# A change to a kernel

A Trainium2 kernel in raw Bass. Each change is traced through the code before it is run; then its result is given, and at the end why.

## The inputs

From the reference program:

~~~python
D_MODEL = 1024
BATCH = 1
SEQ = 256
DEPTH = 2
HEAD_DIM = 64
N_MIX_HEADS = 12
SWA_KV_HEADS = 3
SWA_WINDOW = 128
DIL_GROUPS = ((128, 1), (512, 4), (2048, 16))
DIL_HEADS = 4
MAX_DIL = 16
N_MEM = 256
MEM_HEADS = 4
BLOCK = 128
N_BUCKETS = 32
MAX_DISTANCE = 2048
D_FF = 3584
N_EXPERTS = 8
TOP_K = 2
EPS = 1e-5
NEG = -1e30
SWA_IN = N_MIX_HEADS * HEAD_DIM + 2 * SWA_KV_HEADS * HEAD_DIM + MEM_HEADS * HEAD_DIM
DIL_IN = len(DIL_GROUPS) * 3 * DIL_HEADS * HEAD_DIM + MEM_HEADS * HEAD_DIM
SWA_CAT = N_MIX_HEADS * HEAD_DIM + MEM_HEADS * HEAD_DIM
DIL_CAT = DIL_HEADS * HEAD_DIM + MEM_HEADS * HEAD_DIM
kernel_name = "hybrid_swa_sink_dilated_moe_trunk"
_drawn_inputs = setup_inputs
def setup_inputs(seed: int = 0) -> dict:
    key = jax.random.key(seed)
    ks = iter(jax.random.split(key, 32))
    f32 = jnp.float32
    n_even, n_odd = (DEPTH + 1) // 2, DEPTH // 2
    def nrm(shape, scale):
        return jax.random.normal(next(ks), shape, f32) * scale
    def gain(shape):
        return 1.0 + nrm(shape, 0.02)
    d = D_MODEL
    return {
        "x": nrm((BATCH, SEQ, d), 1.0),
        "mem": nrm((BATCH, N_MEM, d), 1.0),
        "rel_bias_table": nrm((N_BUCKETS, N_MIX_HEADS), 0.2),
        "mem_norm": gain((d,)),
        "norm_mix": gain((DEPTH, d)),
        "norm_ffn": gain((DEPTH, d)),
        "final_norm": gain((d,)),
        "swa_w_in": nrm((n_even, d, SWA_IN), d ** -0.5),
        "swa_sinks": nrm((n_even, N_MIX_HEADS), 0.5),
        "swa_w_mem_kv": nrm((n_even, d, 2 * MEM_HEADS * HEAD_DIM), d ** -0.5),
        "swa_w_out": nrm((n_even, SWA_CAT, d), SWA_CAT ** -0.5),
        "dil_w_in": nrm((n_odd, d, DIL_IN), d ** -0.5),
        "dil_w_mem_kv": nrm((n_odd, d, 2 * MEM_HEADS * HEAD_DIM), d ** -0.5),
        "dil_w_out": nrm((n_odd, DIL_CAT, d), DIL_CAT ** -0.5),
        "ffn_gate": nrm((n_even, d, D_FF), d ** -0.5),
        "ffn_up": nrm((n_even, d, D_FF), d ** -0.5),
        "ffn_down": nrm((n_even, D_FF, d), D_FF ** -0.5),
        "router": nrm((n_odd, d, N_EXPERTS), d ** -0.5),
        "moe_gate": nrm((n_odd, N_EXPERTS, d, D_FF), d ** -0.5),
        "moe_up": nrm((n_odd, N_EXPERTS, d, D_FF), d ** -0.5),
        "moe_down": nrm((n_odd, N_EXPERTS, D_FF, d), D_FF ** -0.5),
    }
def setup_inputs(seed=0):
    import zlib
    import numpy as np
    out = dict(_drawn_inputs(seed))
    spreads = {}
    factors = {'mem_norm': 6.672,
     'norm_mix': 5.164,
     'final_norm': 7.513,
     'swa_sinks': 6.37,
     'norm_ffn': 3.579}
    for name, (base, spread) in spreads.items():
        noise = np.random.default_rng([zlib.crc32(name.encode()), seed]).standard_normal(out[name].shape)
        drawn = base * np.exp(spread * noise) if base else spread * noise
        out[name] = __import__('jax').numpy.asarray(drawn.astype(out[name].dtype))
    for name, factor in factors.items():
        out[name] = (out[name] * factor).astype(out[name].dtype)
    return out
~~~

## The kernel

This version passes the check below. Parts that the changes do not touch are left out, as marked.

~~~python
from contextlib import ExitStack
import numpy as np
import concourse.bass as bass
from concourse import mybir
F32 = mybir.dt.float32
F32R = mybir.dt.float32r
I32 = mybir.dt.int32
ACT = mybir.ActivationFunctionType
ALU = mybir.AluOpType
AX = mybir.AxisListType
P = 128
D = 1024
SEQ = 256
TILES = SEQ // P
KT = D // P
DFF = 3584
FCH = 512
STEPS = DFF // FCH
FT = FCH // P
NE = 8
HD = 64
NH = 12
MH = 4
ITEMS = NH + MH
# ... lines 25 to 27 left out
RAW = 6
CUT = 3
UNIT = 2048
SWA_IN = 1408
DIL_IN = 2560
MAX_OVER = (2 * SEQ) // (P + 1)
JOBS = NE + MAX_OVER
COLS = JOBS + 1
RLEN = 3 * P
CHUNKS = (
    [("mk0", 512, 8, 0), ("mk1", 512, 8, 0)]
    + [("si", min(512, SWA_IN - o), 8, o) for o in range(0, SWA_IN, 512)]
    + [("so", 512, 8, o) for o in range(0, D, 512)]
    + [("di", 512, 8, o) for o in range(0, DIL_IN, 512)]
    + [("do", 512, 4, o) for o in range(0, D, 512)]
# ... lines 43 to 45 left out
    first, n, ffn = [], 0, None
    for name, _, rows, _ in CHUNKS:
# ... lines 48 to 52 left out
FIRST, FFN0, MOE0 = plan_units()
C_SI, C_SO, C_DI, C_DO = 2, 5, 7, 12
ACT_EV = [sum(CHUNKS[i][0] not in ("so", "do") for i in range(c + 1)) for c in range(len(CHUNKS))]
DVE_EV = [sum(2 if CHUNKS[i][0] in ("so", "do") else 1 for i in range(c + 1)) for c in range(len(CHUNKS))]
TR_BANKS = [4, 4, 4, 4, 4, 2, 4]
TR0 = [sum(TR_BANKS[:i]) for i in range(len(TR_BANKS) + 1)]
T_MEM, T_MIX0, T_CAT0, T_FFN0, T_MIX1, T_CAT1, T_ROUTE = range(7)
XT_FREE = [0, FIRST[C_SI], FIRST[C_SO], FFN0, FIRST[C_DI], FIRST[C_DO]]
# ... lines 61 to 86 left out
def wait(eng, sem, value):
    if not isinstance(value, int) or value > 0:
        eng.wait_ge(sem, value)
def free(ap, *dims):
    return bass.AP(ap.tensor, ap.offset, [list(ap.ap[0])] + [list(d) for d in dims])
def trunk(nc, x, mem, rel_bias_table, mem_norm, norm_mix, norm_ffn, final_norm, swa_w_in, swa_sinks,
# ... lines 93 to 102 left out
    gains = [mem_norm, norm_mix[0, :], norm_ffn[0, :], norm_mix[1, :], norm_ffn[1, :], final_norm]
    bias_rows = [nc.dram_tensor(f"bias_rows_{i}", (NH, RLEN), F32, kind="Internal").ap() for i in range(2)]
    ctx = ExitStack()
    with ctx:
        def sb(name, shape, dt=F32, scope=ctx):
            return scope.enter_context(nc.sbuf_tensor(name, shape, dt))
        def sem(name):
            return ctx.enter_context(nc.semaphore(name))
        raw = sb("raw", [P, RAW, UNIT])
        whi = sb("whi", [P, CUT, UNIT], F32R)
        wlo = sb("wlo", [P, CUT, UNIT], F32R)
        h = sb("h", [P, TILES, D])
        hn = sb("hn", [P, TILES, D])
        xhi = sb("xhi", [P, KT, SEQ], F32R)
        xlo = sb("xlo", [P, KT, SEQ], F32R)
        gain = sb("gain", [P, 2, D])
        memkv = sb("memkv", [P, 2, TILES, 512])
# ... lines 120 to 122 left out
        ident, anti, before, ones, iota = (mats[:, i * P:(i + 1) * P] for i in range(5))
        tri, eps, expert_no = mats[:, 640:704], mats[:, 704:705], mats[:, 705:713]
        ssq, std, rstd = stats[:, 0:12], stats[:, 16:28], stats[:, 32:44]
        with ExitStack() as mix:
            proj = sb("proj", [P, TILES, DIL_IN], scope=mix)
            bias = sb("bias", [P, NH, SEQ], scope=mix)
            qk = sb("qk", [HD, 2, 512], scope=mix)
            probs = sb("probs", [P, 2, 512], scope=mix)
            probsT = sb("probsT", [P, 2, 512], scope=mix)
            oraw = sb("oraw", [P, TILES, ITEMS, HD], scope=mix)
            sm = sb("sm", [P, 512], scope=mix)
        with ExitStack() as glu:
# ... lines 135 to 148 left out
            rt = sb("rt", [P, 1024], scope=glu)
            rw = sb("rw", [P, KT, NE], scope=glu)
            pos = sb("pos", [P, TILES, COLS], scope=glu)
# ... lines 152 to 157 stand in the diff
        xtf = memkv[:, :, :, :].rearrange("p l t c -> p (l t c)").rearrange("p (k t) -> p k t", k=KT)
        ps = ctx.enter_context(nc.psum_tensor("ps", [P, 8, 512], F32))
# ... lines 160 to 166 stand in the diff
            sem("table_one"), sem("rows_mm"), sem("rows_sb"), sem("rows_out"), sem("bias_in"))
        sq_done, std_done, rstd_done, hn_done = sem("sq_done"), sem("std_done"), sem("rstd_done"), sem("hn_done")
        tr_done, xhi_ready, xlo_ready = sem("tr_done"), sem("xhi_ready"), sem("xlo_ready")
        chunk_done, ev_act, ev_dve, y0_done = sem("chunk_done"), sem("ev_act"), sem("ev_dve"), sem("y0_done")
        qkT_done, qk_ready, s_done, nmr_done, nm_ready = (
            sem("qkT_done"), sem("qk_ready"), sem("s_done"), sem("nmr_done"), sem("nm_ready"))
        p_ready, pT_done, pT_ready, o_done, o_out = (
            sem("p_ready"), sem("pT_done"), sem("pT_ready"), sem("o_done"), sem("o_out"))
        fexp_in, fexp_out, cat_done = sem("fexp_in"), sem("fexp_out"), sem("cat_done")
        dve_chain = sem("dve_chain")
# ... lines 177 to 183 left out
        pick_ready, gx_done, put_done, gxhi, gxlo, put_out, put_now = (
            sem("pick_ready"), sem("gx_done"), sem("put_done"), sem("gxhi"), sem("gxlo"), sem("put_out"),
            sem("put_now"))
        yhi_ready, ylo_ready, sc_done, h_added = sem("yhi_ready"), sem("ylo_ready"), sem("sc_done"), sem("h_added")
# ... lines 188 to 199 left out
        B_U, B_G, B_Y = (0, 1), (2, 3), ((4, 5), (6, 7))
        B_X, B_PUT, B_SC = (6, 7), 3, (1, 3, 6, 7)
# ... lines 202 to 217 left out
        def _(sp):
            for t in range(TILES):
                sp.dma_start(hn[:, t, :], mem[0, t * P:(t + 1) * P, :]).then_inc(mem_in[t], 16)
            def load(c, rounds, src):
                wait(sp, lo_ready, c + RAW * rounds - RAW + 1)
                dst = raw[:, c % RAW, 0:span(c)].rearrange("p (k f) -> p k f", k=src.shape[-2])
                sp.dma_start(dst, src).then_inc(raw_full[c % RAW], 16)
            def load_chunks(lo, hi):
                for k in range(lo, hi):
                    name, width, rows_, off = CHUNKS[k]
                    for i in range(rows_ // 4):
# ... lines 229 to 234 stand in the diff
            with sp.Fori(1, STEPS) as s:
                for i in range(4):
                    load(FFN0 - 2 + i, s, ffn_in[i // 2][:, i % 2 * 4:i % 2 * 4 + 4, bass.ds(s * FCH, FCH)])
# ... lines 238 to 263 left out
            for t in range(TILES):
                sp.wait_ge(hn_done, 2 * 5 + t + 1)
                sp.dma_start(out[0, t * P:(t + 1) * P, :], hn[:, t, :]).then_inc(out_done, 16)
            sp.wait_ge(out_done, 16 * TILES)
        @block.gpsimd
        def _(pool):
            def load_gain(k):
                if k >= 2:
                    pool.wait_ge(hn_done, 2 * (k - 2) + 2)
# ... lines 273 to 280 stand in the diff
            pool.dma_start(bias_rows[0], rows[0:NH, 0, :]).then_inc(rows_out, 16)
            for g in range(3):
                pool.dma_start(bias_rows[1][4 * g:4 * g + 4, :], rows[0:4, 1 + g, :]).then_inc(rows_out, 16)
            pool.wait_ge(rows_out, 64)
# ... lines 285 to 299 left out
        def _(act):
# ... lines 301 to 307 left out
            def cut_upto(n):
                while nxt[0] < n:
                    cut(nxt[0], 0)
                    nxt[0] += 1
# ... lines 312 to 315 left out
            def norm_root(k, t, src):
                wait(act, sq_done, 2 * k + t)
                act.activation(squares[:, :], src[:, t, :], ACT.Square,
                               accum_out=ssq[:, 2 * k + t:2 * k + t + 1]).then_inc(sq_done, 1)
                act.wait_ge(sq_done, 2 * k + t + 1)
# ... lines 321 to 327 stand in the diff
            def chunk_out(c, dst):
                cut_upto(FIRST[c] + CHUNKS[c][2] // 4 + 2)
                act.wait_ge(chunk_done, c + 1)
                act.activation(dst, ps[:, 4 + 2 * (c % 2), 0:CHUNKS[c][1]], ACT.Copy).then_inc(ev_act, 1)
            def attention(layer):
                base = ITEMS * layer
                for n in range(ITEMS + 1):
                    if n < ITEMS:
                        act.wait_ge(qkT_done, base + n + 1)
                        wait(act, s_done, base + n - 1)
                        act.activation(qk[:, n % 2, :], ps[0:HD, 0, :], ACT.Copy).then_inc(qk_ready, 1)
# ... lines 339 to 369 left out
            for t in range(TILES):
                xT_hi(T_MEM, t)
                cut_upto(t + 1)
            act.wait_ge(x_in, 16)
# ... lines 374 to 389 stand in the diff
                xT_hi(T_CAT0, t)
            preload(ACT.Sqrt)
            cut_upto(FFN0 + 1)
            for t in range(TILES):
                act.wait_ge(ev_dve, DVE_EV[C_SO + 1] - 1 + t)
# ... lines 395 to 422 left out
            for c in range(C_DI, C_DO):
                chunk_out(c, proj[:, 0, CHUNKS[c][3]:CHUNKS[c][3] + CHUNKS[c][1]])
            attention(1)
# ... lines 426 to 435 stand in the diff
                    act.activation(part(xtf, half, t), four(b), ACT.Copy).then_inc(xtf_ready, 1)
            for t in range(TILES):
                act.wait_ge(hn_done, 9 + t)
                act.activation(nhi[:, t, :], hn[:, t, :], ACT.Copy).then_inc(nhi_ready, 1)
            preload(ACT.Exp)
            cut_upto(MOE0 + 3)
# ... lines 442 to 451 stand in the diff
            def y_hi(prev):
                act.wait_ge(units_done, prev * FFN_UNITS + FFN_UNITS + MOE0)
# ... lines 454 to 466 stand in the diff
                    y_hi(prev)
                    for i in range(2, 6):
                        cut(MOE0 + i, r)
                glu_silu(0, r + EV_MOE, units_done, r * 6 + MOE0 + 4)
                if not first:
                    act.wait_ge(sc_done, 4 * prev + 4)
                act.wait_ge(put_out, 2 * job + 2)
                act.activation(put[:, :], put_next[:, :], ACT.Copy).then_inc(put_now, 1)
                act.activation(gate[:, :], gate_next[:, :], ACT.Copy).then_inc(put_now, 1)
                glu_thi(0, r + EV_MOE, r * 6 + MOE0 + 4)
                with act.Fori(1, STEPS) as s:
                    rs = s + job * STEPS
                    for i in range(4):
                        cut(MOE0 + i, rs)
                    glu_silu(0, rs + EV_MOE, units_done, rs * 6 + MOE0 + 2)
# ... lines 482 to 498 stand in the diff
            nxt = [0]
            chain = [0]
            def link(ins):
                chain[0] += 1
                ins.then_inc(dve_chain, 1)
                dve.wait_ge(dve_chain, chain[0])
            def cut(c, rounds):
                dve.wait_ge(hi_ready, c + RAW * rounds + 1)
                n = span(c)
                dve.tensor_tensor(wlo[:, c % CUT, 0:n], raw[:, c % RAW, 0:n], whi[:, c % CUT, 0:n].bitcast(F32),
                                  ALU.subtract).then_inc(lo_ready, 1)
            def cut_upto(n):
                while nxt[0] < n:
                    cut(nxt[0], 0)
                    nxt[0] += 1
            def norm(k, t, src):
# ... lines 515 to 521 stand in the diff
                for b, half in token_banks(op, t):
                    dve.wait_ge(xhi_ready, TR0[op] + b + 1)
                    dve.tensor_tensor(part(xlo, half, t), four(b), part(xhi, half, t).bitcast(F32), ALU.subtract)\
                        .then_inc(xlo_ready, 1)
            def chunk_out(c, dst):
                cut_upto(FIRST[c] + CHUNKS[c][2] // 4 + 2)
                dve.wait_ge(units_done, FIRST[c] + CHUNKS[c][2] // 4)
                dve.tensor_copy(dst, ps[:, 5 + 2 * (c % 2), 0:CHUNKS[c][1]]).then_inc(ev_dve, 1)
            def chunk_add(c, t):
                cols = slice(CHUNKS[c][3], CHUNKS[c][3] + 512)
                if t == 0:
                    dve.wait_ge(chunk_done, c + 1)
                else:
                    dve.wait_ge(units_done, FIRST[c] + CHUNKS[c][2] // 4)
                dve.tensor_tensor(h[:, t, cols], h[:, t, cols], ps[:, 4 + 2 * (c % 2) + t, :], ALU.add)\
                    .then_inc(ev_dve, 1)
            nm = sm[:, 32:64].rearrange("p (q i) -> p q i", q=2)
            den = sm[:, 64:96].rearrange("p (q i) -> p q i", q=2)
            wts = sm[:, 96:128].rearrange("p (q i) -> p q i", q=2)
            def attention(layer, factors, weights):
                base = ITEMS * layer
                for n in range(1, ITEMS + 2):
                    i = n - 1
                    if i < ITEMS:
# ... lines 546 to 562 left out
                        dve.tensor_scalar(free(sm[:, 32 + i:33 + i], (16, 2)), free(sm[:, i:i + 1], (16, 2)), -0.125,
                                          None, ALU.mult).then_inc(nm_ready, 1)
                    i = n - 2
                    if 0 <= i < ITEMS:
                        dve.wait_ge(pT_done, base + i + 1)
                        wait(dve, o_done, base + i - 1)
                        w = 384 if i < NH else 512
                        dve.tensor_copy(probsT[:, i % 2, 0:w], ps[:, 1 + (base + i) % 2, 0:w]).then_inc(pT_ready, 1)
                    if n in (6, 10, 14):
                        g = (n - 6) // 4
                        dve.wait_ge(o_done, 4 * (4 * layer + g + 1))
                        dve.tensor_copy(oraw[:, :, 4 * g:4 * g + 4, :].rearrange("p q i d -> p q (i d)"),
# ... lines 575 to 583 stand in the diff
                    .then_inc(cat_done, 1)
            def factors0():
                f = sm[:, 128:152].rearrange("p (q i) -> p q i", q=2)
# ... lines 587 to 594 left out
            def weights0():
                f = sm[:, 128:152].rearrange("p (q i) -> p q i", q=2)
                es = sm[:, 152:176].rearrange("p (q i) -> p q i", q=2)
                tmp = sm[:, 200:224].rearrange("p (q i) -> p q i", q=2)
                dve.wait_ge(fexp_out, 1)
# ... lines 600 to 610 stand in the diff
                link(dve.tensor_tensor(low, nm[:, :, 0:4], nm[:, :, 4:8], ALU.min))
                link(dve.tensor_tensor(low, low, nm[:, :, 8:12], ALU.min))
                for g in range(3):
                    last = dve.tensor_tensor(f[:, :, g, :], low, nm[:, :, 4 * g:4 * g + 4], ALU.subtract)
                last.then_inc(fexp_in, 1)
            def weights1():
                f = sm[:, 128:152].rearrange("p (q g i) -> p q g i", q=2, g=3)
                tmp = sm[:, 200:224].rearrange("p (q g i) -> p q g i", q=2, g=3)
                tot = sm[:, 184:192].rearrange("p (q i) -> p q i", q=2)
                dve.wait_ge(fexp_out, 2)
                link(dve.tensor_tensor(sm[:, 200:224].rearrange("p (q i) -> p q i", q=2),
                                       sm[:, 128:152].rearrange("p (q i) -> p q i", q=2), den[:, :, 0:NH], ALU.mult))
                link(dve.tensor_tensor(tot, tmp[:, :, 0, :], tmp[:, :, 1, :], ALU.add))
# ... lines 624 to 638 stand in the diff
            def glu_tlo(t, ev):
                dve.wait_ge(thi_ready, ev + 1)
                dve.tensor_tensor(tlo[:, :, t * P:(t + 1) * P], ps[:, B_G[t], :].rearrange("p (k t) -> p k t", k=FT),
# ... lines 642 to 645 left out
            for t in range(TILES):
                xT_lo(T_MEM, t)
                cut_upto(t + 1)
# ... lines 649 to 663 stand in the diff
            for t in range(TILES):
                chunk_add(C_SO, t)
# ... lines 666 to 691 left out
            def ffn_add(t):
# ... lines 693 to 696 left out
                for b in range(2):
                    dve.tensor_tensor(h[:, t, b * 512:(b + 1) * 512], h[:, t, b * 512:(b + 1) * 512],
                                      ps[:, B_Y[t][b], :], ALU.add).then_inc(ffn_added, 1)
# ... lines 700 to 705 left out
            xT_lo(T_MIX1, 1)
            for c in range(C_DI, C_DO):
# ... lines 708 to 722 stand in the diff
            dve.memset(zero[:, :].bitcast(F32), 0.0).then_inc(zero_set, 1)
            dve.memset(pos[:, :, :], -1.0)
# ... lines 725 to 733 left out
            top, tot = rt[:, 352:354], rt[:, 354:356]
# ... lines 735 to 766 left out
            def table_of_jobs():
# ... lines 768 to 779 left out
                for t in range(TILES):
# ... lines 781 to 784 left out
                    link(dve.tensor_tensor(pr, oh3, free(comb[:, t, 0:1], (0, MAX_OVER), (1, NE)), ALU.mult))
                    link(dve.tensor_reduce(comb[:, t, NE:JOBS], pr, AX.X, ALU.add))
# ... lines 787 to 793 stand in the diff
                for t in range(TILES):
                    dve.tensor_scalar(pick[:, t, :], iota, pos[:, t, bass.ds(q, 1)], None, ALU.is_equal)\
                        .then_inc(pick_ready, 1)
            def gather_lo(q):
                for b in range(2):
                    dve.wait_ge(gxhi, 2 * q + b + 1)
                    dve.tensor_tensor(xlo[:, 4 * b:4 * b + 4, 0:P], four(B_X[b]),
                                      xhi[:, 4 * b:4 * b + 4, 0:P].bitcast(F32), ALU.subtract).then_inc(gxlo, 1)
            def y_lo(prev):
                for b in range(2):
                    dve.wait_ge(yhi_ready, 2 * prev + 1 + b)
                    dve.scalar_tensor_tensor(ylo[:, b * 512:(b + 1) * 512], ps[:, B_Y[0][b], :], gate[:, 0:1],
                                             yhi[:, b * 512:(b + 1) * 512].bitcast(F32), ALU.mult, ALU.subtract)\
                        .then_inc(ylo_ready, 1)
            def add_scattered(prev):
                for n in range(4):
                    dve.wait_ge(sc_done, 4 * prev + 1 + n)
# ... lines 811 to 817 stand in the diff
                if first:
                    table_of_jobs()
                    build_pick(1)
                    for i in range(3, 6):
                        cut(MOE0 + i, 0)
                    glu_mul(0, EV_MOE)
                else:
# ... lines 825 to 831 stand in the diff
                    add_scattered(prev)
                glu_tlo(0, r + EV_MOE)
                with dve.Fori(1, STEPS) as s:
                    rs = s + job * STEPS
                    for i in range(4):
                        cut(MOE0 + i, rs)
                    glu_mul(0, rs + EV_MOE)
# ... lines 839 to 855 stand in the diff
        def _(pe):
            def three(dst, ahi, alo, bhi, blo, start, stop):
                pe.matmul(dst, ahi, bhi, start=start, stop=False)
                pe.matmul(dst, ahi, blo, start=False, stop=False)
                return pe.matmul(dst, alo, bhi, start=False, stop=stop)
            def transpose_x(op, t):
                turned = op in (T_CAT0, T_CAT1)
                for b, half in token_banks(op, t):
                    for j in range(4):
                        kt = 4 * half + j
                        dst, src = ps[:, b, j * P:(j + 1) * P], hn[:, t, kt * P:(kt + 1) * P]
# ... lines 867 to 871 left out
            def norm_transposed(k, op, t):
                pe.wait_ge(hn_done, 2 * k + t + 1)
                transpose_x(op, t)
            def chunk(c, op=None, between=None):
                _, width, rows_, _ = CHUNKS[c]
                if c >= 2:
                    pe.wait_ge(ev_act, ACT_EV[c - 2])
                    pe.wait_ge(ev_dve, DVE_EV[c - 2])
                n_units = rows_ // 4
                if op is None:
                    order = [(i, t) for i in range(n_units) for t in range(TILES)]
                else:
                    order = [(i, t) for t in range(TILES) for i in range(n_units)]
                for step, (i, t) in enumerate(order):
                    u = FIRST[c] + i
                    pe.wait_ge(lo_ready, u + 1)
                    if op is not None:
                        pe.wait_ge(xlo_ready, TR0[op] + t * n_units + i + 1)
                    dst = ps[:, 4 + 2 * (c % 2) + t, 0:width]
                    for j in range(4):
                        kt = 4 * i + j
                        cols = slice(j * width, (j + 1) * width)
                        last = three(dst, xhi[:, kt, t * P:(t + 1) * P], xlo[:, kt, t * P:(t + 1) * P],
                                     whi[:, u % CUT, cols], wlo[:, u % CUT, cols], kt == 0, kt == 4 * n_units - 1)
                    if t == TILES - 1:
                        last.then_inc(units_done, 1)
                    elif i == n_units - 1:
                        last.then_inc(chunk_done, 1)
                    if step == 0 and between is not None:
                        between()
            def attention(layer):
                base = ITEMS * layer
                for n in range(ITEMS + 3):
# ... lines 905 to 914 left out
                    if 0 <= i < ITEMS:
# ... lines 916 to 919 left out
                        for qb in range(TILES):
                            nk = w0 if qb == 0 else SEQ
                            dst = ps[:, bank, qb * w0:qb * w0 + nk]
# ... lines 923 to 948 left out
            def in_tile(c, rounds, t, bank, half):
                for j in range(4):
                    kt = 4 * half + j
                    cols = slice(j * FCH, (j + 1) * FCH)
# ... lines 953 to 955 left out
            def unit_in(c, rounds, tiles, bank, half, first_tile_done=None):
                pe.wait_ge(lo_ready, c + RAW * rounds + 1)
                for t in range(tiles):
                    last = in_tile(c, rounds, t, bank, half)
                    if first_tile_done is not None and t == 0:
                        last.then_inc(first_tile_done, 1)
                last.then_inc(units_done, 1)
            def out_tile(c, t, half, final):
                for j in range(2):
                    ft = 2 * half + j
                    for b in range(2):
                        cols = slice(j * D + b * 512, j * D + b * 512 + 512)
# ... lines 968 to 981 left out
            def products_in(c, rounds, tiles, ev=None):
                for i in range(2):
                    unit_in(c + i, rounds, tiles, B_U, i)
                if ev is not None:
                    pe.wait_ge(tlo_ready, ev)
                unit_in(c + 2, rounds, tiles, B_G, 0)
                unit_in(c + 3, rounds, tiles, B_G, 1, g_done if tiles > 1 else None)
# ... lines 989 to 991 left out
                        pe.matmul(ps[:, B_Y[t][b], :], zero[:, 0:P], zero[:, :], start=True, stop=False)
            pe.wait_ge(const_in, 16)
# ... lines 994 to 999 stand in the diff
            for g in range(4):
                n = NH if g == 0 else 4
# ... lines 1002 to 1015 stand in the diff
            def mixed_transposed(layer, op, t):
                pe.wait_ge(cat_done, 2 * layer + t + 1)
                transpose_x(op, t)
# ... lines 1019 to 1022 left out
            for t in range(TILES):
                for i in range(2):
                    pe.wait_ge(lo_ready, FFN0 + i + 1)
# ... lines 1026 to 1044 left out
            for t in range(TILES):
                for i in range(2):
# ... lines 1047 to 1049 left out
                    if t == 1:
                        last.then_inc(units_done, 1)
# ... lines 1052 to 1055 left out
            for c in range(C_DI + 1, C_DO):
                chunk(c)
            pe.wait_ge(ev_act, ACT_EV[C_DO - 1])
# ... lines 1059 to 1066 stand in the diff
                for kt in range(KT):
                    if kt % 4 == 0:
                        pe.wait_ge(xtf_ready, 2 * t + kt // 4 + 1)
# ... lines 1070 to 1078 left out
            pe.matmul(ps[:, B_RANK, NE:2 * NE], before, sel[1], start=False, stop=True).then_inc(rank_done, 1)
            def gather(q):
                pe.wait_ge(pick_ready, 2 * q + 2)
                for kt in range(KT):
                    dst = ps[:, B_X[kt // 4], kt % 4 * P:(kt % 4 + 1) * P]
                    for n, (t, part) in enumerate([(t, part) for t in range(TILES) for part in (nhi, nlo)]):
# ... lines 1085 to 1090 stand in the diff
                for t in range(TILES):
# ... lines 1092 to 1114 stand in the diff
                with pe.Fori(1, STEPS) as s:
                    rs = s + job * STEPS
                    products_in(MOE0 - 2, rs, 1, rs + EV_MOE)
                    unit_out(MOE0 + 2, rs, 1, 0)
                    hidden_t(0, rs + EV_MOE)
# ... lines 1120 to 1126 stand in the diff
            pe.wait_ge(nlo_ready, 2)
            pe.wait_ge(zero_set, 2)
# ... lines 1129 to 1139 stand in the diff
def kernel(**inputs):
    import concourse.bacc as bacc
    from concourse.bass_utils import run_bass_kernel_spmd
# ... lines 1143 to 1152 left out
~~~

## The check

Each version is built for the chip and then run in the instruction-level simulator with its race detector on. The run must end, and the outputs must be finite and agree with the reference within bounds. A version can fail by a data race, a semaphore race, a deadlock, NaN or inf, wrong values, a read of memory that it has not written, or a refusal by the build. The simulator fills memory that was never written with NaN and refuses most reads of bytes that still belong to an earlier tile.

## Change 1, to the kernel above

~~~diff
--- before.py
+++ after.py
@@ -152,6 +152,7 @@
             comb = sb("comb", [P, TILES, COLS], scope=glu)
             jobs_i = sb("jobs_i", [1, 8], I32, scope=glu)
         with ExitStack() as early:
+            sb("under_proj", [P, TILES, DIL_IN], scope=early)
             onehot = sb("onehot", [33, 4, RLEN], scope=early)
             table = sb("table", [33, NH], scope=early)
             rows = sb("rows", [NH, 4, RLEN], scope=early)
@@ -160,7 +161,7 @@
         x_in, const_in, out_done = sem("x_in"), sem("const_in"), sem("out_done")
         mem_in = [sem("mem_in0"), sem("mem_in1")]
         onehot_in, table_in, sink_in, rw_in = sem("onehot_in"), sem("table_in"), sem("sink_in"), sem("rw_in")
-        gain_in = [sem("gain_in0"), sem("gain_in1")]
+        gain_in, x_gain_in = [sem("gain_in0"), sem("gain_in1")], sem("x_gain_in")
         raw_full = [sem(f"raw_full{i}") for i in range(RAW)]
         hi_ready, lo_ready, units_done = sem("hi_ready"), sem("lo_ready"), sem("units_done")
         table_one, rows_mm, rows_sb, rows_out, bias_in = (
@@ -229,6 +230,8 @@
                         load(FIRST[k] + i, 0, chunk_w[name][:, 4 * i:4 * i + 4, off:off + width])
             load_chunks(0, 1)
             sp.dma_start(h[:, :, :], x[0].rearrange("(t p) d -> p t d", p=P)).then_inc(x_in, 16)
+            sp.dma_start(gain[:, 1, :], bass.AP(gains[1].tensor, gains[1].offset, [[0, P], [1, D]]))\
+                .then_inc(x_gain_in, 16)
             load_chunks(1, C_DI)
             for i in range(4):
                 load(FFN0 + i, 0, ffn_in[i // 2][:, i % 2 * 4:i % 2 * 4 + 4, 0:FCH])
@@ -273,8 +276,6 @@
                 pool.dma_start(gain[:, k % 2, :], bass.AP(gains[k].tensor, gains[k].offset, [[0, P], [1, D]]))\
                     .then_inc(gain_in[k % 2], 16)
             load_gain(0)
-            pool.wait_ge(hn_done, 2)
-            load_gain(1)
             pool.dma_start(sm[:, 496:508], bass.AP(swa_sinks.tensor, swa_sinks.offset, [[0, P], [1, NH]]))\
                 .then_inc(sink_in, 16)
             pool.wait_ge(rows_sb, 4)
@@ -321,7 +322,8 @@
                 act.activation(std[:, 2 * k + t:2 * k + t + 1], ssq[:, 2 * k + t:2 * k + t + 1], ACT.Sqrt, bias=eps,
                                scale=1.0 / D).then_inc(std_done, 1)
             def xT_hi(op, t):
-                wait(act, units_done, XT_FREE[op])
+                if (op, t) != (T_MIX0, 0):
+                    wait(act, units_done, XT_FREE[op])
                 for b, half in token_banks(op, t):
                     act.wait_ge(tr_done, TR0[op] + b + 1)
                     act.activation(part(xhi, half, t), four(b), ACT.Copy).then_inc(xhi_ready, 1)
@@ -374,16 +376,17 @@
             for t in range(TILES):
                 norm_root(1, t, h)
             chunk_out(0, memkv[:, 0, 0, :])
+            act.wait_ge(chunk_done, 2)
+            xT_hi(T_MIX0, 0)
+            chunk_out(1, memkv[:, 1, 0, :])
+            xT_hi(T_MIX0, 1)
+            chunk_out(C_SI, proj[:, 0, 0:CHUNKS[C_SI][1]])
             act.wait_ge(rows_mm, 1)
             for g in range(4):
                 n = NH if g == 0 else 4
                 act.activation(rows[0:n, g, :], ps[0:n, g, 0:RLEN], ACT.Copy, scale=8.0).then_inc(rows_sb, 1)
-            chunk_out(1, memkv[:, 1, 0, :])
-            for t in range(TILES):
-                xT_hi(T_MIX0, t)
             preload(ACT.Exp)
-            act.wait_ge(rows_out, 64)
-            for c in range(C_SI, C_SO):
+            for c in range(C_SI + 1, C_SO):
                 chunk_out(c, proj[:, 0, CHUNKS[c][3]:CHUNKS[c][3] + CHUNKS[c][1]])
             attention(0)
             for t in range(TILES):
@@ -426,10 +429,11 @@
             for t in range(TILES):
                 xT_hi(T_CAT1, t)
             preload(ACT.Sqrt)
+            cut_upto(MOE0 + 1)
+            for t in range(TILES):
+                act.wait_ge(ev_dve, DVE_EV[-1] - 2 + 2 * t)
+                norm_root(4, t, h)
             cut_upto(MOE0 + 2)
-            for t in range(TILES):
-                act.wait_ge(ev_dve, DVE_EV[-1] - 1 + t)
-                norm_root(4, t, h)
             for t in range(TILES):
                 for b, half in token_banks(T_ROUTE, t):
                     act.wait_ge(tr_done, TR0[T_ROUTE] + b + 1)
@@ -442,10 +446,11 @@
             act.wait_ge(top_in, 1)
             act.activation(rt[:, 160:176], rt[:, 160:176], ACT.Exp).then_inc(top_exp, 1)
             preload(ACT.Silu)
-            def gather_out(q):
+            def gather_hi(q):
                 for b in range(2):
                     act.wait_ge(gx_done, 2 * q + b + 1)
                     act.activation(xhi[:, 4 * b:4 * b + 4, 0:P], four(B_X[b]), ACT.Copy).then_inc(gxhi, 1)
+            def gather_put(q):
                 act.wait_ge(put_done, q + 1)
                 act.activation(put_next[:, :], ps[:, B_PUT, 0:SEQ], ACT.Copy).then_inc(put_out, 1)
                 act.activation(gate_next[:, :], ps[:, B_PUT, SEQ:SEQ + 1], ACT.Copy).then_inc(put_out, 1)
@@ -454,13 +459,14 @@
                 for b in range(2):
                     act.activation(yhi[:, b * 512:(b + 1) * 512], ps[:, B_Y[0][b], :], ACT.Copy, scale=gate[:, 0:1])\
                         .then_inc(yhi_ready, 1)
-            def expert(prev=None):
+            def expert(prev=None, final=False):
                 first = prev is None
                 job = 0 if first else prev + 1
                 r = job * STEPS
                 if first:
                     for i in range(3, 6):
                         cut(MOE0 + i, 0)
+                    gather_put(0)
                 else:
                     for i in range(2):
                         cut(MOE0 + i, r)
@@ -482,17 +488,20 @@
                     for i in range(2):
                         cut(MOE0 + 4 + i, rs)
                     glu_thi(0, rs + EV_MOE, rs * 6 + MOE0 + 4)
-                gather_out(job + 1)
-            gather_out(0)
+                if not final:
+                    gather_hi(job + 1)
+                    gather_put(job + 1)
+            gather_hi(0)
             expert()
             act.wait_ge(table_ready, 1)
-            more = act.value_load(jobs_i[0:1, 0:1], min_val=NE - 1, max_val=JOBS - 1)
-            with act.Fori(0, more) as prev:
+            middle = act.value_load(jobs_i[0:1, 0:1], min_val=NE - 2, max_val=JOBS - 2)
+            with act.Fori(0, middle) as prev:
                 expert(prev)
+            expert(middle, True)
             preload(ACT.Sqrt)
-            y_hi(more)
-            for t in range(TILES):
-                act.wait_ge(h_added, 4 * more + 2 + 2 * t)
+            y_hi(middle + 1)
+            for t in range(TILES):
+                act.wait_ge(h_added, 4 * middle + 6 + 2 * t)
                 norm_root(5, t, h)
         @block.vector
         def _(dve):
@@ -515,7 +524,10 @@
                 dve.wait_ge(std_done, 2 * k + t + 1)
                 dve.reciprocal(rstd[:, 2 * k + t:2 * k + t + 1], std[:, 2 * k + t:2 * k + t + 1]).then_inc(rstd_done, 1)
                 dve.wait_ge(rstd_done, 2 * k + t + 1)
-                dve.wait_ge(gain_in[k % 2], 16 * (k // 2 + 1))
+                if k == 1:
+                    dve.wait_ge(x_gain_in, 16)
+                else:
+                    dve.wait_ge(gain_in[k % 2], 16 * (k // 2 + 1 - k % 2))
                 dve.scalar_tensor_tensor(hn[:, t, :], src[:, t, :], rstd[:, 2 * k + t:2 * k + t + 1],
                                          gain[:, k % 2, :], ALU.mult, ALU.mult).then_inc(hn_done, 1)
             def xT_lo(op, t):
@@ -575,9 +587,11 @@
                                         ps[:, 6 + g % 2, :].rearrange("p (q c) -> p q c", q=2)).then_inc(o_out, 1)
                     if n == ITEMS - 1:
                         factors()
-                weights()
+                    if n == ITEMS:
+                        weights()
+                link(dve.reciprocal(wts[:, :, NH:], den[:, :, NH:]))
+            def memory_out(layer, t, dst):
                 dve.wait_ge(o_done, 4 * (4 * layer + 4))
-            def memory_out(t, dst):
                 dve.tensor_tensor(dst.rearrange("p (i d) -> p i d", i=MH),
                                   ps[:, 7, t * SEQ:(t + 1) * SEQ].rearrange("p (i d) -> p i d", i=MH),
                                   free(sm[:, 108 + 16 * t:109 + 16 * t], (1, MH), (0, HD)), ALU.mult)\
@@ -600,11 +614,7 @@
                 link(dve.tensor_tensor(tmp, f, den[:, :, 0:NH], ALU.mult))
                 link(dve.tensor_tensor(tmp, tmp, es, ALU.add))
                 link(dve.reciprocal(tmp, tmp))
-                dve.tensor_tensor(wts[:, :, 0:NH], f, tmp, ALU.mult)
-                link(dve.reciprocal(wts[:, :, NH:], den[:, :, NH:]))
-                for t in range(TILES):
-                    dve.tensor_tensor(hn[:, t, 0:NH * HD].rearrange("p (i d) -> p i d", i=NH), oraw[:, t, 0:NH, :],
-                                      free(sm[:, 96 + 16 * t:97 + 16 * t], (1, NH), (0, HD)), ALU.mult)
+                link(dve.tensor_tensor(wts[:, :, 0:NH], f, tmp, ALU.mult))
             def factors1():
                 f = sm[:, 128:152].rearrange("p (q g i) -> p q g i", q=2, g=3)
                 low = sm[:, 176:184].rearrange("p (q i) -> p q i", q=2)
@@ -624,15 +634,8 @@
                 link(dve.tensor_tensor(tot, tot, tmp[:, :, 2, :], ALU.add))
                 link(dve.reciprocal(tot, tot))
                 for g in range(3):
-                    dve.tensor_tensor(wts[:, :, 4 * g:4 * g + 4], f[:, :, g, :], tot, ALU.mult)
-                link(dve.reciprocal(wts[:, :, NH:], den[:, :, NH:]))
-                for t in range(TILES):
-                    last = dve.tensor_tensor(oraw[:, t, 0:NH, :], oraw[:, t, 0:NH, :],
-                                             free(sm[:, 96 + 16 * t:97 + 16 * t], (1, NH), (0, HD)), ALU.mult)
+                    last = dve.tensor_tensor(wts[:, :, 4 * g:4 * g + 4], f[:, :, g, :], tot, ALU.mult)
                 link(last)
-                o = oraw[:, :, :, :].rearrange("p t i d -> p t (i d)")
-                link(dve.tensor_tensor(hn[:, :, 0:256], o[:, :, 0:256], o[:, :, 256:512], ALU.add))
-                dve.tensor_tensor(hn[:, :, 0:256], hn[:, :, 0:256], o[:, :, 512:NH * HD], ALU.add)
             def glu_mul(t, ev):
                 dve.wait_ge(silu_ready, ev + 1)
                 dve.tensor_tensor(act_h[:, t, :], ps[:, B_U[t], :], silu[:, t, :], ALU.mult).then_inc(act_ready, 1)
@@ -649,15 +652,16 @@
             for t in range(TILES):
                 norm(1, t, h)
             chunk_out(0, memkv[:, 0, 1, :])
+            xT_lo(T_MIX0, 0)
             chunk_out(1, memkv[:, 1, 1, :])
-            for t in range(TILES):
-                xT_lo(T_MIX0, t)
-            dve.wait_ge(rows_out, 64)
+            xT_lo(T_MIX0, 1)
             for c in range(C_SI, C_SO):
                 chunk_out(c, proj[:, 1, CHUNKS[c][3]:CHUNKS[c][3] + CHUNKS[c][1]])
             attention(0, factors0, weights0)
             for t in range(TILES):
-                memory_out(t, hn[:, t, NH * HD:])
+                dve.tensor_tensor(hn[:, t, 0:NH * HD].rearrange("p (i d) -> p i d", i=NH), oraw[:, t, 0:NH, :],
+                                  free(sm[:, 96 + 16 * t:97 + 16 * t], (1, NH), (0, HD)), ALU.mult)
+                memory_out(0, t, hn[:, t, NH * HD:])
             for t in range(TILES):
                 xT_lo(T_CAT0, t)
             cut_upto(FIRST[C_SO + 1] + 2)
@@ -708,15 +712,19 @@
                 chunk_out(c, proj[:, 1, CHUNKS[c][3]:CHUNKS[c][3] + CHUNKS[c][1]])
             attention(1, factors1, weights1)
             for t in range(TILES):
-                memory_out(t, hn[:, t, 256:512])
+                link(dve.tensor_tensor(oraw[:, t, 0:NH, :], oraw[:, t, 0:NH, :],
+                                       free(sm[:, 96 + 16 * t:97 + 16 * t], (1, NH), (0, HD)), ALU.mult))
+                o = oraw[:, t, :, :].rearrange("p i d -> p (i d)")
+                link(dve.tensor_tensor(hn[:, t, 0:256], o[:, 0:256], o[:, 256:512], ALU.add))
+                dve.tensor_tensor(hn[:, t, 0:256], hn[:, t, 0:256], o[:, 512:NH * HD], ALU.add)
+                memory_out(1, t, hn[:, t, 256:512])
             for t in range(TILES):
                 xT_lo(T_CAT1, t)
-            cut_upto(MOE0)
-            for t in range(TILES):
-                chunk_add(C_DO, t)
-            cut_upto(MOE0 + 1)
+            chunk_add(C_DO, 0)
             chunk_add(C_DO + 1, 0)
             norm(4, 0, h)
+            cut_upto(MOE0 + 1)
+            chunk_add(C_DO, 1)
             chunk_add(C_DO + 1, 1)
             norm(4, 1, h)
             cut_upto(MOE0 + 2)
@@ -787,7 +795,7 @@
                 link(dve.tensor_tensor(pr, oh3, free(expert_no, (0, MAX_OVER), (1, NE)), ALU.mult))
                 dve.tensor_reduce(rt[:, 570:570 + MAX_OVER], pr, AX.X, ALU.add)
                 link(dve.tensor_reduce(rt[:, 569:570], over, AX.X, ALU.add))
-                link(dve.tensor_scalar(rt[:, 568:569], rt[:, 569:570], NE - 1.0, None, ALU.add))
+                link(dve.tensor_scalar(rt[:, 568:569], rt[:, 569:570], NE - 2.0, None, ALU.add))
                 dve.tensor_copy(jobs_i[0:1, 0:2 + MAX_OVER], rt[0:1, 568:570 + MAX_OVER]).then_inc(table_ready, 1)
             def build_pick(q):
                 wait(dve, put_done, q)
@@ -811,7 +819,7 @@
                     t, b = n // 2, n % 2
                     dve.tensor_tensor(h[:, t, b * 512:(b + 1) * 512], h[:, t, b * 512:(b + 1) * 512],
                                       ps[:, B_SC[n], :], ALU.add).then_inc(h_added, 1)
-            def expert(prev=None):
+            def expert(prev=None, final=False):
                 first = prev is None
                 job = 0 if first else prev + 1
                 r = job * STEPS
@@ -825,7 +833,8 @@
                     for i in range(2):
                         cut(MOE0 + i, r)
                     y_lo(prev)
-                    build_pick(job + 1)
+                    if not final:
+                        build_pick(job + 1)
                     for i in range(2, 6):
                         cut(MOE0 + i, r)
                     glu_mul(0, r + EV_MOE)
@@ -839,17 +848,19 @@
                     for i in range(2):
                         cut(MOE0 + 4 + i, rs)
                     glu_tlo(0, rs + EV_MOE)
-                gather_lo(job + 1)
+                if not final:
+                    gather_lo(job + 1)
             cut_upto(MOE0 + 3)
             combine_gates()
             gather_lo(0)
             expert()
             dve.wait_ge(table_ready, 1)
-            more = dve.value_load(jobs_i[0:1, 0:1], min_val=NE - 1, max_val=JOBS - 1)
-            with dve.Fori(0, more) as prev:
+            middle = dve.value_load(jobs_i[0:1, 0:1], min_val=NE - 2, max_val=JOBS - 2)
+            with dve.Fori(0, middle) as prev:
                 expert(prev)
-            y_lo(more)
-            add_scattered(more)
+            expert(middle, True)
+            y_lo(middle + 1)
+            add_scattered(middle + 1)
             for t in range(TILES):
                 norm(5, t, h)
         @block.tensor
@@ -994,6 +1005,11 @@
             for t in range(TILES):
                 norm_transposed(0, T_MEM, t)
             chunk(0, T_MEM)
+            def x_transposed():
+                for t in range(TILES):
+                    norm_transposed(1, T_MIX0, t)
+            chunk(1, T_MEM, x_transposed)
+            chunk(C_SI, T_MIX0)
             pe.wait_ge(onehot_in, 16)
             pe.wait_ge(table_in, 16)
             pe.wait_ge(table_one, 1)
@@ -1002,14 +1018,9 @@
                 heads = table[:, 0:NH] if g == 0 else table[:, 4 * g - 4:4 * g]
                 last = pe.matmul(ps[0:n, g, 0:RLEN], heads, onehot[:, g, :], start=True, stop=True)
             last.then_inc(rows_mm, 1)
-            def x_transposed():
-                pe.wait_ge(rows_sb, 4)
-                for t in range(TILES):
-                    norm_transposed(1, T_MIX0, t)
-            chunk(1, None, x_transposed)
-            pe.wait_ge(xlo_ready, TR0[T_MIX0 + 1])
-            for c in range(C_SI, C_SO):
+            for c in range(C_SI + 1, C_SO):
                 chunk(c)
+            pe.wait_ge(rows_sb, 4)
             pe.wait_ge(ev_act, ACT_EV[C_SO - 1])
             pe.wait_ge(ev_dve, DVE_EV[C_SO - 1])
             attention(0)
@@ -1059,8 +1070,21 @@
             pe.wait_ge(ev_dve, DVE_EV[C_DO - 1])
             attention(1)
             mixed_transposed(1, T_CAT1, 0)
-            chunk(C_DO, T_CAT1, lambda: mixed_transposed(1, T_CAT1, 1))
-            chunk(C_DO + 1)
+            pe.wait_ge(ev_act, ACT_EV[C_DO - 1])
+            pe.wait_ge(ev_dve, DVE_EV[C_DO - 1])
+            for t in range(TILES):
+                for c in (C_DO, C_DO + 1):
+                    u = FIRST[c]
+                    pe.wait_ge(lo_ready, u + 1)
+                    pe.wait_ge(xlo_ready, TR0[T_CAT1] + t + 1)
+                    for kt in range(4):
+                        cols = slice(kt * 512, (kt + 1) * 512)
+                        last = three(ps[:, 4 + 2 * (c % 2) + t, :], xhi[:, kt, t * P:(t + 1) * P],
+                                     xlo[:, kt, t * P:(t + 1) * P], whi[:, u % CUT, cols], wlo[:, u % CUT, cols],
+                                     kt == 0, kt == 3)
+                    last.then_inc(chunk_done if t == 0 else units_done, 1)
+                    if t == 0 and c == C_DO:
+                        mixed_transposed(1, T_CAT1, 1)
             pe.wait_ge(rw_in, 16)
             for t in range(TILES):
                 norm_transposed(4, T_ROUTE, t)
@@ -1085,6 +1109,7 @@
                         last = pe.matmul(dst, part[:, t, kt * P:(kt + 1) * P], pick[:, t, :], start=n == 0, stop=n == 3)
                     if kt % 4 == 3:
                         last.then_inc(gx_done, 1)
+            def gather_put(q):
                 for t in range(TILES):
                     pe.transpose(ps[:, B_PUT, t * P:(t + 1) * P], pick[:, t, :].bitcast(F32), ident)
                 pe.wait_ge(comb_ready, 1)
@@ -1092,23 +1117,31 @@
                     last = pe.matmul(ps[:, B_PUT, SEQ:SEQ + 1], pick[:, t, :].bitcast(F32), comb[:, t, bass.ds(q, 1)],
                                      start=t == 0, stop=t == 1)
                 last.then_inc(put_done, 1)
-            def scatter(prev):
+            def scatter(prev, final=False):
                 pe.wait_ge(put_now, 2 * prev + 2)
                 pe.wait_ge(ylo_ready, 2 * prev + 2)
-                pe.wait_ge(put_out, 2 * prev + 4)
+                if not final:
+                    pe.wait_ge(put_out, 2 * prev + 4)
                 for n in range(4):
                     t, b = n // 2, n % 2
                     pe.matmul(ps[:, B_SC[n], :], put[:, t * P:(t + 1) * P], yhi[:, b * 512:(b + 1) * 512],
                               start=True, stop=False)
                     pe.matmul(ps[:, B_SC[n], :], put[:, t * P:(t + 1) * P], ylo[:, b * 512:(b + 1) * 512],
                               start=False, stop=True).then_inc(sc_done, 1)
-            def expert(prev=None):
+            def expert(prev=None, final=False):
                 first = prev is None
                 job = 0 if first else prev + 1
                 r = job * STEPS
-                pe.wait_ge(gxlo, 2 * job + 2)
-                products_in(MOE0, r, 1)
-                if not first:
+                if first:
+                    for i in range(2):
+                        pe.wait_ge(gxlo, i + 1)
+                        unit_in(MOE0 + i, 0, 1, B_U, i)
+                    for i in range(2):
+                        unit_in(MOE0 + 2 + i, 0, 1, B_G, i)
+                    gather_put(0)
+                else:
+                    pe.wait_ge(gxlo, 2 * job + 2)
+                    products_in(MOE0, r, 1)
                     scatter(prev)
                 clear_y(1)
                 hidden_t(0, r + EV_MOE)
@@ -1120,7 +1153,9 @@
                     unit_out(MOE0 + 3, rs, 1, 1)
                 if not first:
                     pe.wait_ge(h_added, 4 * prev + 4)
-                gather(job + 1)
+                if not final:
+                    gather(job + 1)
+                    gather_put(job + 1)
                 pe.wait_ge(tlo_ready, r + EV_MOE + STEPS)
                 for i in range(2):
                     unit_out(MOE0 + FFN_UNITS - 2 + i, r, 1, i, True)
@@ -1129,11 +1164,11 @@
             gather(0)
             expert()
             pe.wait_ge(table_ready, 1)
-            more = pe.value_load(jobs_i[0:1, 0:1], min_val=NE - 1, max_val=JOBS - 1)
-            with pe.Fori(0, more) as prev:
+            middle = pe.value_load(jobs_i[0:1, 0:1], min_val=NE - 2, max_val=JOBS - 2)
+            with pe.Fori(0, middle) as prev:
                 expert(prev)
-            pe.wait_ge(gxlo, 2 * more + 4)
-            scatter(more)
+            expert(middle, True)
+            scatter(middle + 1, True)
 _INS = ["x", "mem", "rel_bias_table", "mem_norm", "norm_mix", "norm_ffn", "final_norm", "swa_w_in", "swa_sinks",
         "swa_w_mem_kv", "swa_w_out", "dil_w_in", "dil_w_mem_kv", "dil_w_out", "ffn_gate", "ffn_up", "ffn_down",
         "router", "moe_gate", "moe_up", "moe_down"]
~~~

### Trace

1. Hunks in order.
   - H1 adds `under_proj` ahead of `onehot`, `table`, `rows`.
   - H2, H3, H4, H11 load gain row 1 from SP on `x_gain_in` and count `gain_in[1]` anew.
   - H5 lets `xT_hi(T_MIX0, 0)` skip its `units_done` wait.
   - The Act start interleaves chunk 1, `xT_hi(T_MIX0, t)` and chunk `C_SI`, and drops `rows_out`. DVE and PE follow.
   - Act's and DVE's `norm(4, …)` order and `ev_dve` counts change. PE writes C_DO and C_DO+1 tile by tile (banks 4 to 7, `chunk_done`, `units_done`).
   - `weights()` moves to n == ITEMS. The `oraw` products move into the per-tile loops.
   - The job count becomes `NE - 2.0` plus overflow, the last expert is peeled with `final=True`, and `gather_put` is split from `gather`. On PE the first expert runs `gather_put(0)` after four `unit_in` calls.

2. Gains. `load_gain(3)` is now the first increment of `gain_in[1]`: 16 * (1 + 1 - 1) = 16. For k=5 it is 16 * (2 + 1 - 1) = 32. Even k keep 16, 32, 48. For k=1, `x_gain_in` 16 matches the one SP DMA. `load_gain(3)` waits `hn_done` 4, which is after norm 1. The counts agree.

3. Does the chunk 1 reordering overwrite `xhi` while it is read? `chunk(1, T_MEM, x_transposed)` runs tile 0 units 2 and 3, then tile 1. The second of those carries `chunk_done` to 2, and Act waits for 2 before `xT_hi(T_MIX0, 0)`. Tile 1 waits `XT_FREE[1] = FIRST[C_SI] = 4` on `units_done`, met only after (t1, i1). DVE writes `xlo` after `xhi_ready`, so it follows. Transposes go to banks 0 to 3, and PE waits `hn_done` 3, which DVE gives after its T_MEM reads. Units 2 and 3 are cut in `chunk_out(0)` (`cut_upto(4)`), before anything PE blocks on. No cycle here.

4. The rows matmuls write banks 0 to 3 after `chunk(C_SI, T_MIX0)`, which waited all four `xlo_ready` counts, so the transposes have been read. `pe.wait_ge(rows_sb, 4)` stands before `attention(0)` reuses bank 0. Ordered.

5. What do the `early` tiles now lie on? `under_proj` has the size of `proj`, so `onehot` starts where `bias` starts. `onehot` is 4*384*4 = 6144 B, `table` 48 B, `rows` 6144 B: 12336 B. `bias` is 12*256*4 = 12288 B. The last 48 B of `rows` (before any padding) lie on `qk[:, 0, …]`. The DMA of `rows[0:4, 3, :]` reads those bytes, and Act's first `qk` copy writes them after `qkT_done`. The removed `act.wait_ge(rows_out, 64)` used to order the two. A `bias_in` wait on PE ahead of the first transpose would also order them, but lines 905 to 914 are left out. This stays a possible race, not a settled one.

6. C_DO on PE. `chunk_done` rises for c=12 then 13 in tile 0, and `units_done` for both in tile 1; `chunk_add` waits match. Both units were cut by `chunk_out(C_DO - 1)`, whose bound is FIRST[C_DO - 1] + 4 = FIRST[C_DO] + 2. Banks 6 and 7 were last read by DVE before `cat_done`, which `mixed_transposed` waits for. After the two tile 0 adds `ev_dve` is `DVE_EV[-1] - 2`, and after tile 1 it is the full count, as Act waits. Sound.

7. `weights()` at n=16 reads den 0:12 after `fexp_out`; Act's emission point is in lines left out. The nm for item 15 is already produced earlier in trip 16, so no printed line shows a cycle. The memory reciprocals come after the loop and are linked before use.

8. Final expert: job = middle + 1. `scatter(middle + 1, True)` waits `put_now` 2*(middle + 1) + 2, which Act gives after `put_out` of the same count, so bank 3 has been read. Bank 6 and 7 readers are covered by the `h_added` wait. SP's use of `jobs_i` is left out.

9. The first expert, by hand. What does each engine need before `put_done` becomes 1?
   - DVE before it: `cut_upto(MOE0 + 3)` cuts units up to MOE0+2, so `lo_ready` is MOE0+3. Then come `combine_gates()`, `gather_lo(0)`, and `expert()`.
   - DVE in the first expert, lines unchanged: `table_of_jobs()`, then `build_pick(1)`, then `for i in range(3, 6): cut(MOE0 + i, 0)`.
   - `build_pick(q)` begins `wait(dve, put_done, q)`. With q=1 that is `wait_ge(put_done, 1)`.
   - `put_done` is incremented by `last.then_inc(put_done, 1)`, now inside `gather_put`.
   - PE: `gather(0)`, then in `expert()` `unit_in(MOE0)`, `unit_in(MOE0 + 1)`, `unit_in(MOE0 + 2)`, `unit_in(MOE0 + 3)`, and only then `gather_put(0)`.

10. `unit_in(c, 0, …)` begins `pe.wait_ge(lo_ready, c + RAW * rounds + 1)`. For MOE0 the wait is MOE0+1, for MOE0+1 it is MOE0+2, for MOE0+2 it is MOE0+3; all are met. For MOE0+3 it is MOE0+4. The increment that makes MOE0+4 is DVE's `cut(MOE0 + 3, 0)`, which stands after `build_pick(1)` on DVE's stream. So PE waits for DVE's cut, and DVE waits for PE's `gather_put(0)`.

11. Can another engine break it? Could a left-out DVE line make the cut sooner? `lo_ready` comes from DVE's `cut`, and the explicit loop over 3 to 5 after `build_pick(1)` cuts MOE0+3 there; an earlier cut would count that unit twice. Act gets no further either: `cut(MOE0 + 3)` runs on Act, but `gather_put(0)` there waits `put_done` 1. Before the change, `gather(0)` contained the transposes and `put_done` ahead of all `unit_in` calls, so `build_pick(1)` was released first. The split removed that order. The engines' streams are in order and independent, with semaphores as the only link, as the Trainium skill's architecture page states, so no schedule passes this point.

12. Weighing. The cycle at `build_pick(1)` and `unit_in(MOE0 + 3)` is certain on every schedule. The overlap of `rows` and `qk` is earlier in the run but hangs on left-out waits, so it ranks second. The forecast is that the run stops in the first MoE expert, with PE waiting for `lo_ready` MOE0+4 and DVE waiting for `put_done` 1.

Verdict before the run: it deadlocks (chance of passing: 4 in 100).

### Result

The version failed with a data race.

~~~text
RaceCondition: Single-core race (core 0)
WRITE(qk) without proper synchronization with prior op READ(rows) that updates rows_out to 64, but this WRITE only waited on rows_out >= 0. The prior op is SDMA packets on SWDGE queue 0 (qPoolDynamic) engines 0,1,2,3 (#5 on engine 0).
Prior Instruction I-441 :  PL DMACopy out=[dt.float32@bias_rows_1_set+3072:[[384, 4], [1, 384]]] in=[dt.float32@rows_set+1152:[[1536, 4], [1, 384]]] queue=qPoolDynamic mode=Copy oob_is_err=True cce_op=AluOpType.bypass single_packet=False ant_dge_precooked=False  update:S[rows_out]+=16
Current Instruction I-553 : ACT Activation wait:S[qkT_done]>=1 out=[dt.float32@qk_set:[[1024, 64], [1, 512]]] in=[dt.float32@ps_set:[[4096, 64], [1, 512]], 0, 1, 0] func=ActivationFunctionType.Copy  update:S[qk_ready]++1
~~~

## Trying a fix

Step 5 found it: `WRITE(qk)` by I-553, with `rows_out >= 0`, meets the DMA I-441 reading `rows_set+1152`, which raises `rows_out` to 64. Act needs that wait before `attention(0)`. The cycle of steps 9 to 11 is mended too: DVE's cuts go before `build_pick(1)`.

~~~diff
--- before.py
+++ after.py
@@ -389,4 +389,5 @@
             for c in range(C_SI + 1, C_SO):
                 chunk_out(c, proj[:, 0, CHUNKS[c][3]:CHUNKS[c][3] + CHUNKS[c][1]])
+            act.wait_ge(rows_out, 64)
             attention(0)
             for t in range(TILES):
@@ -826,7 +827,7 @@
                 if first:
                     table_of_jobs()
-                    build_pick(1)
                     for i in range(3, 6):
                         cut(MOE0 + i, 0)
+                    build_pick(1)
                     glu_mul(0, EV_MOE)
                 else:
~~~

All four stores of `rows` end before Act first writes `qk`, and Pool needs only `rows_sb` 4, given earlier, so that wait closes no cycle. With its cuts first, DVE feeds `unit_in(MOE0 + 3)`, PE reaches `gather_put(0)`, and `build_pick(1)` follows. The risk is in left-out lines: the slot waits in Act's `cut`, and SP's use of `jobs_i`, whose first entry is now one lower. Chance of passing: 80 in 100.

The patched version passed the check.

The run confirms that the reported race is gone and that the run ends with outputs in bounds; the patched version was not run on a chip. Act's wait cures the race and gives up only the overlap of its first `qk` copy with the stores of `rows`. The second hunk was not tested alone, and no run showed the deadlock. PE's `gather_put(0)` ahead of its fourth `unit_in` would also break the cycle.

## Why change 1 failed

A compute engine's write to bytes that an earlier DMA reads must be ordered after that DMA's completion, for instance by a wait of its own or through a chain of waits; the Trainium skill's big-picture page says that engines meet only through semaphores. Before the change the early tiles lay inside the 20480 B where `proj` begins, and the two `rows_out` waits held back the `proj` writes. A chip would be exposed too: a late DMA could store `qk` values into `bias_rows[1]`. Not run.

The trace in hindsight. Step 5 held, but it left the overlap as "a possible race", supposing that a `bias_in` wait might precede the first transpose. The printed waits pointed the other way: PE enters `attention(0)` after `rows_sb`, `ev_act` and `ev_dve`, and `rows_sb` 4 says only that `rows` was written, not that the DMAs have read it.

Step 12 therefore ranked wrongly. `attention(0)` runs before the first expert, so the race is met before any deadlock there.

The cycle of steps 9 to 11 still follows from the printed lines. The failing run stopped at the race and did not show it, and the patched version does not have it, since `build_pick(1)` now follows the three cuts.

To carry over. When a change moves a buffer under new neighbours and deletes a wait, add up the bytes at the end of the aliased range. For every overlap, find what orders the new first write after the old reader's completion, a direct wait or a chain of waits, and rank faults by where they come in the run.
